# A change to a kernel

A Trainium2 kernel in raw Bass. Each change is traced through the code before it is run; then its result is given, and at the end why.

## The inputs

From the reference program:

~~~python
D_MODEL = 1024
BATCH = 1
SEQ = 1024
DEPTH = 1
D_MIX = D_MODEL
D_HGRN = D_MIX // 2
D_CONV = D_MIX - D_HGRN
HGRN_HEAD_DIM = 128
HGRN_HEADS = D_HGRN // HGRN_HEAD_DIM
CHUNK = 64
CONV_WIDTH = 31
CONV_PAD = CONV_WIDTH // 2
N_IN = 5 * D_HGRN + 2 * D_CONV
PEER_HEADS = 8
PEER_KEYS = 128
PEER_EXPERTS = PEER_KEYS * PEER_KEYS
PEER_TOPK = 16
PEER_DKEY = 256
PEER_HALF = PEER_DKEY // 2
PEER_BLOCK = 128
EPS = 1e-6
kernel_name = 'hgrn2_conformer_peer_hybrid_encoder'
_drawn_inputs = setup_inputs
def setup_inputs(seed: int = 0) -> dict:
    key = jax.random.key(seed)
    ks = jax.random.split(key, 24)
    nrm = jax.random.normal
    f32 = jnp.float32
    Dm = D_MODEL
    return {
        'x': nrm(ks[0], (BATCH, SEQ, Dm), f32),
        'c': nrm(ks[1], (BATCH, Dm), f32),
        'ada_w': nrm(ks[2], (DEPTH, Dm, 6 * Dm), f32) * (0.5 * Dm ** -0.5),
        'ada_b': nrm(ks[3], (DEPTH, 6 * Dm), f32) * 0.02,
        'norm_mix_g': 1.0 + 0.05 * nrm(ks[4], (DEPTH, Dm), f32),
        'w_in': nrm(ks[5], (DEPTH, Dm, N_IN), f32) * Dm ** -0.5,
        'lb_gamma_fwd': 0.1 * nrm(ks[6], (DEPTH + 1, D_HGRN), f32),
        'lb_gamma_bwd': 0.1 * nrm(ks[7], (DEPTH + 1, D_HGRN), f32),
        'hgrn_norm_g': 1.0 + 0.05 * nrm(ks[8], (DEPTH, D_HGRN), f32),
        'conv_w': nrm(ks[9], (DEPTH, CONV_WIDTH, D_CONV), f32) * CONV_WIDTH ** -0.5,
        'conv_b': 0.02 * nrm(ks[10], (DEPTH, D_CONV), f32),
        'conv_ln_g': 1.0 + 0.05 * nrm(ks[11], (DEPTH, D_CONV), f32),
        'conv_ln_b': 0.02 * nrm(ks[12], (DEPTH, D_CONV), f32),
        'w_out': nrm(ks[13], (DEPTH, D_MIX, Dm), f32) * D_MIX ** -0.5,
        'norm_ffn_g': 1.0 + 0.05 * nrm(ks[14], (DEPTH, Dm), f32),
        'peer_wq': nrm(ks[15], (DEPTH, Dm, PEER_HEADS * PEER_DKEY), f32) * Dm ** -0.5,
        'peer_keys1': nrm(ks[16], (DEPTH, PEER_KEYS, PEER_HALF), f32) * PEER_HALF ** -0.5,
        'peer_keys2': nrm(ks[17], (DEPTH, PEER_KEYS, PEER_HALF), f32) * PEER_HALF ** -0.5,
        'peer_u': nrm(ks[18], (DEPTH, PEER_EXPERTS, Dm), f32) * Dm ** -0.5,
        'peer_v': nrm(ks[19], (DEPTH, PEER_EXPERTS, Dm), f32),
        'final_ada_w': nrm(ks[20], (Dm, 2 * Dm), f32) * (0.5 * Dm ** -0.5),
        'final_ada_b': 0.02 * nrm(ks[21], (2 * Dm,), f32),
        'final_norm_g': 1.0 + 0.05 * nrm(ks[22], (Dm,), f32),
    }
def setup_inputs(seed=0):
    import zlib
    import numpy as np
    out = dict(_drawn_inputs(seed))
    spreads = {}
    factors = {'norm_mix_g': 2.798,
     'lb_gamma_fwd': 8.0,
     'lb_gamma_bwd': 8.0,
     'hgrn_norm_g': 3.813,
     'conv_b': 16.163,
     'conv_ln_g': 11.946,
     'conv_ln_b': 29.683,
     'norm_ffn_g': 3.073}
    for name, (base, spread) in spreads.items():
        noise = np.random.default_rng([zlib.crc32(name.encode()), seed]).standard_normal(out[name].shape)
        drawn = base * np.exp(spread * noise) if base else spread * noise
        out[name] = __import__('jax').numpy.asarray(drawn.astype(out[name].dtype))
    for name, factor in factors.items():
        out[name] = (out[name] * factor).astype(out[name].dtype)
    return out
~~~

## The kernel

This version passes the check below. Parts that the changes do not touch are left out, as marked.

~~~python
from contextlib import ExitStack
import numpy as np
import concourse.bass as bass
from concourse import mybir
F32 = mybir.dt.float32
BF16 = mybir.dt.bfloat16
F32R = mybir.dt.float32r
U32 = mybir.dt.uint32
I32 = mybir.dt.int32
ALU = mybir.AluOpType
ACT = mybir.ActivationFunctionType
AX = mybir.AxisListType
P = 128
T = 1024
D = 1024
DC = D // P
HALF = 512
HEADS = 4
CHUNK = 64
# ... lines 20 to 33 left out
NB = T // P
WT = 32
EPS = 1e-6
LOWEST = -3.0e38
COL = {}
# ... lines 39 to 45 left out
KB = 1024
BASE = 16512
R0 = BASE
F0 = BASE + 128 * KB
# ... lines 50 to 53 left out
def two(ap):
    return ap.rearrange("p (h t) -> p h t", h=2)
def rev(ap, back):
    return ap[:, ::-1] if back else ap
def constants(nc, m, io, sem):
    dma = sem("cols_in")
    with nc.Block() as block:
        @block.sync
        def _(sp):
            sp.dma_start(m.cols[:, :], io["cols"]).then_inc(dma, 16)
            sp.dma_start(m.keysT[:, :, :], io["keysT"]).then_inc(dma, 16)
            sp.wait_ge(dma, 32)
# ... lines 66 to 71 stand in the diff
            pool.memset(m.mask[:, :, :], 1)
            pool.drain()
            pool.affine_select(out=m.ident[:, :], in_=m.ident[:, :], compare_op=ALU.not_equal, fill=1.0,
# ... lines 75 to 85 left out
def step1(nc, m, io, sem):
    at = m.at
# ... lines 88 to 90 left out
    sq = at("s1_sq", [P, 2, T], F32, F0 + 32 * KB)
    r = at("s1_r", [P, T], F32, F0 + 48 * KB)
    raw = at("s1_raw", [P, 2, T], F32, F0 + 40 * KB)
    lbt = at("s1_lbt", [P, 8, HEADS], F32, F0 + 61 * KB)
    col = m.col
    ctx = ExitStack()
    with ctx:
        ps_mod = ctx.enter_context(nc.psum_tensor("s1_mod", [P, 2 * DC], F32))
        ps_row = [ctx.enter_context(nc.psum_tensor(f"s1_row{v}", [P, D], F32)) for v in range(2)]
        ps_ss = ctx.enter_context(nc.psum_tensor("s1_ss", [P, T], F32))
        x_in = [sem(f"s1_x_in{k}") for k in range(DC)]
        ada_in = [sem(f"s1_ada_in{k}") for k in range(4)]
        cact_done, sq_ready, sq_used = sem("s1_cact"), sem("s1_sq_r"), sem("s1_sq_u")
        row_ready, row_taken = sem("s1_row_r"), sem("s1_row_t")
        ss_ready, inv_ready, r_ready, mod_ready = sem("s1_ss"), sem("s1_inv"), sem("s1_r_s"), sem("s1_mod_r")
# ... lines 106 to 109 left out
        def _(sp):
            for k in range(DC):
                sp.dma_start(x[:, k, :], io["xT"][k]).then_inc(x_in[k], 16)
            for n in range(4):
                v, ks = n // 2, slice(n % 2 * 4, n % 2 * 4 + 4)
                sp.dma_start(ada[:, v, ks, :], io["ada"][v][:, ks, :]).then_inc(ada_in[n], 16)
            sp.wait_ge(sq_used, DC)
            for n in range(2):
                sp.dma_start(raw[:, n, :], io["w_in"][n].rearrange("p k m -> p (k m)")).then_inc(w_in[n], 16)
        @block.scalar
        def _(act):
            act.activation(m.cact[:, :], col("c"), ACT.Silu).then_inc(cact_done, 1)
            for k in range(DC):
                act.wait_ge(x_in[k], 16)
                if k >= 2:
                    act.wait_ge(sq_used, k - 1)
                act.activation(sq[:, k % 2, :], x[:, k, :], ACT.Square).then_inc(sq_ready, 1)
# ... lines 127 to 129 left out
            act.activation(r[:, :], r[:, :], ACT.Sqrt).then_inc(r_ready, 1)
# ... lines 131 to 147 left out
        def _(pe):
# ... lines 149 to 155 left out
            mm2.then_inc(ss_ready, 1)
# ... lines 157 to 173 left out
        def _(dve):
# ... lines 175 to 182 left out
            dve.wait_ge(ss_ready, 1)
            dve.tensor_scalar(r[:, :], ps_ss[:, :], 1.0 / D, EPS, ALU.mult, ALU.add)
            dve.drain()
            dve.reciprocal(r[:, :], r[:, :]).then_inc(inv_ready, 1)
# ... lines 187 to 203 left out
            dve.scalar_tensor_tensor(m.mods[:, 1, :], m.mods[:, 1, :], 1.0, col("g_mix"), ALU.add, ALU.mult)
            dve.drain()
            def remainder(k):
                dve.wait_ge(hi_ready, k + 1)
                dve.tensor_tensor(m.hn_lo[:, :, k, :], two(x[:, k, :]), m.hn_hi[:, :, k, :].bitcast(F32), ALU.subtract)
            for k in range(DC):
                dve.tensor_scalar(x[:, k, :], x[:, k, :], m.mods[:, 1, k:k + 1],
                                  m.mods[:, 0, k:k + 1], ALU.mult, ALU.add).then_inc(y_ready, 1)
                if k >= 2:
# ... lines 213 to 221 stand in the diff
    def begin(self, pe):
        for s in range(2):
            pe.sem_inc(self.arrived[s], 16)
        for count, start in ((self.rounded, 2), (self.split, 4), (self.used, 2)):
            pe.sem_inc(count, start)
    def load(self, sp, pair, s, src):
        sp.wait_ge(self.split, pair * 2 + s + 1)
        sp.dma_start(self.raw[s][:, :, :], src).then_inc(self.arrived[s], 16)
    def round(self, act, pair, s):
        act.wait_ge(self.arrived[s], pair * 16 + 16)
        act.wait_ge(self.used, pair * 2 + s + 1)
        act.activation(self.hi[s][:, :, :], self.raw[s][:, :, :], ACT.Copy).then_inc(self.rounded, 1)
    def remainder(self, pool, pair, s):
        pool.wait_ge(self.rounded, pair * 2 + s + 1)
        pool.tensor_tensor(self.lo[s][:, :, :], self.raw[s][:, :, :], self.hi[s][:, :, :].bitcast(F32),
# ... lines 237 to 251 stand in the diff
    h.low = [m.at(f"head_low{d}", [P, T], F32, F0 + W * d) for d in range(2)]
    h.kk = [m.at(f"head_k{d}", [P, T], F32, F0 + W * (2 + d)) for d in range(2)]
    h.q, h.vT = (m.at(f"head_{n}", [P, T], F32, F0 + W * k) for n, k in (("q", 4), ("vT", 5)))
    return h
def step2(nc, m, io, sem):
    at, col = m.at, m.col
    A_SLOTS, A_PER = 5, 12
    head0 = m.head
    f = F0 + 28 * KB
# ... lines 261 to 265 left out
    e = R0 + 80 * KB
    ada = at("s2_ada", [P, A_SLOTS, D], F32, e)
    vec = at("s2_vec", [P, 6, D], F32, e + 20 * KB)
# ... lines 269 to 275 stand in the diff
        sig_ready, glu_done = sem("s2_sig_r"), sem("s2_glu")
        conv_done, mu_ready, d_ready, sq_ready, sq_used = (sem(f"s2_{n}") for n in ("conv", "mu", "d", "sqr", "squ"))
        var_ready, inv_ready, r_ready, xr, stored = (sem(f"s2_{n}") for n in ("var", "inv", "r_s", "xr", "out"))
# ... lines 279 to 281 left out
        evac = sem("s2_evac")
        H0 = 2 * CONV_C
        block = ctx.enter_context(nc.Block())
        @block.sync
        def _(sp):
# ... lines 287 to 289 left out
            def rows(items):
                for n in items:
# ... lines 292 to 294 left out
                    sp.dma_start(ada[:, n % A_SLOTS, :], io["ada"][2 + v][:, k, :]).then_inc(ada_in[n % A_SLOTS], 16)
# ... lines 296 to 303 left out
        def _(act):
            def sigmoid(c):
                act.wait_ge(w.used, c * 2 + 3)
                act.wait_ge(glu_done, c + 1)
                act.activation(sig[:, :], ps[0][:, :], ACT.Sigmoid).then_inc(sig_ready, 1)
            def take(n):
                act.wait_ge(w.used, H0 + n + 3)
# ... lines 311 to 318 left out
                act.drain().then_inc(evac, 1)
            def take_row(v):
                act.wait_ge(row_ready, v + 1)
                act.activation(vec[0:1, v, :], (ps_mu, ps_var)[v % 2][0:1, :], ACT.Copy).then_inc(row_taken, 1)
            act.sem_inc(sig_ready, 1)
# ... lines 324 to 342 left out
            for c in range(CONV_C):
                act.wait_ge(xr, c + 1)
                lg, lb = COL["ln_g"][0] + c, COL["ln_b"][0] + c
                act.activation(acc[:, c, :], acc[:, c, :], ACT.Silu, scale=m.cols[:, lg:lg + 1],
                               bias=m.cols[:, lb:lb + 1])
# ... lines 348 to 356 left out
        def _(pe):
# ... lines 358 to 400 left out
            for c in range(CONV_C):
                pe.wait_ge(sq_ready, c + 1)
# ... lines 403 to 408 left out
        def _(dve):
            dve.sem_inc(glu_done, 1)
# ... lines 411 to 413 left out
            bias = m.cols[:, COL["conv_b"][0]:COL["conv_b"][1]]
            for c in range(CONV_C):
                dve.wait_ge(sig_ready, c + 2)
                dve.wait_ge(w.used, c * 2 + 4)
                dve.tensor_tensor(hp[:, PAD:PAD + T], ps[1][:, :], sig[:, :], ALU.mult).then_inc(glu_done, 1)
# ... lines 419 to 439 left out
            dve.reciprocal(r[:, :], r[:, :]).then_inc(inv_ready, 1)
# ... lines 441 to 443 left out
def step3(nc, m, io, sem):
    at = m.at
    W = 4 * KB
# ... lines 447 to 456 left out
    st = [at(f"s3_st{d}", [P, NB, P], F32, e + 16 * KB + W * d) for d in range(2)]
    kt = [at(f"s3_kt{d}", [P, NB, P], F32, e + 24 * KB + W * d) for d in range(2)]
    sq = at("s3_sq", [P, T], F32, e + 24 * KB)
    r = at("s3_r", [P, T], F32, e + 41 * KB)
    dec = at("s3_dec", [P, 2, NCH], F32, e + 32 * KB)
# ... lines 462 to 469 stand in the diff
        k_ready = [sem(f"s3_k_r{d}") for d in range(2)]
        log_ready = [sem(f"s3_log{d}") for d in range(2)]
# ... lines 472 to 476 left out
        q_ready, v_ready, g_ready = sem("s3_q_r"), sem("s3_v_r"), sem("s3_g_r")
        v_turned, vtok_ready = sem("s3_vturn"), sem("s3_vtok_r")
# ... lines 479 to 485 stand in the diff
        def allowed(quad, d):
            t0 = quad // 2 * CHUNK + (quad % 2 * 32 if d == 0 else 0)
            t1 = quad // 2 * CHUNK + (CHUNK if d == 0 else quad % 2 * 32 + 32)
            return slice(32 * quad, 32 * quad + 32), t0, t1
        def place(part, d, odd, i):
            first = odd if d == 0 else 1 - odd
# ... lines 492 to 498 stand in the diff
        def _(sp):
            with sp.Fori(1, NT // 2) as n:
                for s in range(2):
# ... lines 502 to 515 stand in the diff
            pool.drain()
            pool.memset(reset[:, 0::CHUNK], 0.0)
            for d in range(2):
                pool.memset(st[d][:, :, :], 0.0)
                pool.memset(state[d][:, 0, :], 0.0)
            pool.drain().then_inc(const, 1)
# ... lines 522 to 531 stand in the diff
                n = tile_of(kind, h)
                if 0 in ks:
                    w.ready(pe, n // 2, n % 2)
                    if n >= 2:
                        pe.wait_ge(evac, n - 1)
                mm = project(pe, ps[n % 2], w.hi[n % 2], w.lo[n % 2], m.hn_hi, m.hn_lo, ks)
                if DC - 1 in ks:
                    mm.then_inc(w.used, 1)
# ... lines 540 to 542 left out
            def recurrence(h):
                count = [0, 0]
                def batch(i, make):
                    b = i % 2
                    if 9 * h + count[b]:
                        pe.wait_ge(pm_used[b], 9 * h + count[b])
# ... lines 549 to 551 left out
                    mm.then_inc(pm_ready[b], 1)
                pe.wait_ge(v_ready, h + 1)
                if h:
                    pe.wait_ge(o_copied, h)
                    pe.wait_ge(sq_ready, h)
# ... lines 557 to 587 left out
                for b in range(2):
                    pe.wait_ge(pm_used[b], 9 * h + 8)
# ... lines 590 to 597 left out
                mm.then_inc(o_ready, 1)
            def sums(h):
                pe.wait_ge(sq_ready, h + 1)
                for b in range(2):
                    pe.matmul(pm[b][:, :], m.ones[:, :], sq[:, b * HALF:(b + 1) * HALF],
                              start=True, stop=True).then_inc(pm_ready[b], 1)
            w.begin(pe)
            project_tiles(1, "ff", "fb", "q")
            for h in range(HEADS):
                recurrence(h)
                if h + 2 < HEADS:
                    project_tiles(h + 2, "ff")
                    sums(h)
                    project_tiles(h + 2, "fb", "q")
# ... lines 612 to 618 stand in the diff
                if n < NT + 2:
                    w.round(act, n // 2, n % 2)
            def forget(h, d):
                n = tile_of(("ff", "fb")[d], h)
                act.wait_ge(w.used, n + 3)
                if h:
                    act.wait_ge(factors[d], h)
                act.activation(low[d][:, :], ps[n % 2][:, :], ACT.Sigmoid)
                act.activation(kk[d][:, :], ps[n % 2][:, :], ACT.Sigmoid, scale=-1.0)
                act.drain().then_inc(k_ready[d], 1)
                act.sem_inc(evac, 1)
                round_tile(n + 2)
            def query(h):
                n = tile_of("q", h)
                act.wait_ge(w.used, n + 3)
# ... lines 634 to 637 left out
                act.sem_inc(evac, 1)
                round_tile(n + 2)
            def value(h):
                n = tile_of("v", h)
                act.wait_ge(w.used, n + 3)
# ... lines 643 to 646 left out
                act.sem_inc(evac, 1)
                round_tile(n + 2)
            def gate(h):
                n = tile_of("g", h)
                act.wait_ge(w.used, n + 3)
# ... lines 652 to 655 left out
                act.sem_inc(evac, 1)
                round_tile(n + 2)
            def power(h, d):
                act.wait_ge(prep[d], h + 1)
                last = CHUNK - 1 if d == 0 else 0
                act.activation(ku[d][:, :], ku[d][:, :], ACT.Exp).then_inc(ku_power[d], 1)
                act.activation(kr[d][:, :], qr[d][:, :], ACT.Exp, scale=-1.0)
                act.activation(dec[:, d, :], qe[d][:, last::CHUNK], ACT.Exp)
                act.drain()
                act.activation(qr[d][:, :], qr[d][:, :], ACT.Exp)
                act.activation(qe[d][:, :], qe[d][:, :], ACT.Exp)
                act.drain().then_inc(powers[d], 1)
            def root_of(h):
# ... lines 669 to 674 stand in the diff
                                   bias=m.lb[:, d, h:h + 1])
                    act.drain().then_inc(log_ready[d], 1)
            for made in (*k_ready, q_ready, v_ready):
                act.sem_inc(made, 1)
# ... lines 679 to 681 left out
            for h in range(HEADS):
# ... lines 683 to 692 left out
                for d in range(2):
                    for half in range(2):
                        act.wait_ge(pm_ready[half], 9 * h + d + 1)
                        act.activation(kt[d][:, 4 * half:4 * half + 4, :],
                                       pm[half][:, :].rearrange("p (b v) -> p b v", b=4), ACT.Copy)
                        act.drain().then_inc(pm_used[half], 1)
                if h:
                    act.wait_ge(done, h)
                    act.dma_start(m.mix[h - 1], o[:, :]).then_inc(stored, 16)
                if nxt:
                    if h + 2 < HEADS:
                        value(h + 1)
                    logs(h + 1)
                gate(h)
# ... lines 707 to 724 stand in the diff
        @block.vector
        def _(dve):
            chunks = lambda ap: ap.rearrange("p (n c) -> p n c", c=CHUNK)
            def prepare(h):
                for d in range(2):
                    mid, last = (CHUNK // 2 - 1, CHUNK - 1) if d == 0 else (CHUNK // 2, 0)
                    dve.wait_ge(k_ready[d], h + 1)
                    dve.tensor_scalar(kk[d][:, :], kk[d][:, :], m.omlb[:, d, h:h + 1], None, ALU.mult)
                    if h:
                        dve.wait_ge(o_ready, h)
# ... lines 735 to 737 left out
                    dve.tensor_tensor_scan(rev(qe[d][:, :], d), reset[:, :], rev(low[d][:, :], d), 0.0,
                                           ALU.mult, ALU.add)
                    dve.drain()
                    b = chunks(qe[d][:, :])
                    spread = lambda i: b[:, :, i:i + 1].broadcast_to([P, NCH, CHUNK])
                    dve.tensor_tensor(chunks(qr[d][:, :]), b, spread(mid), ALU.subtract)
# ... lines 744 to 752 stand in the diff
                gain = COL["g_hgrn"][0] + h
                dve.scalar_tensor_tensor(o[:, :], o[:, :], m.cols[:, gain:gain + 1], g[:, :], ALU.mult, ALU.mult)
                dve.drain().then_inc(done, 1)
            prepare(0)
            for h in range(HEADS):
# ... lines 758 to 768 left out
                for d in range(2):
                    for half in range(2):
                        dve.wait_ge(pm_ready[half], 9 * h + 3 + d)
# ... lines 772 to 776 left out
                        dve.drain().then_inc(pm_used[half], 1)
                for part in range(4):
                    for odd in range(2):
                        dve.wait_ge(pm_ready[odd], 9 * h + 5 + part)
                    for j in range(4):
                        for d in range(2):
                            n = 4 * part + j
                            c = NCH - 1 - n if d else n
                            if n < NCH - 1:
                                slot = 2 * d + j // 2
                                dve.scalar_tensor_tensor(state[d][:, n + 1, :], state[d][:, n, :], dec[:, d, c:c + 1],
                                                         pm[c % 2][:, slot * P:(slot + 1) * P], ALU.mult, ALU.add)
# ... lines 789 to 794 stand in the diff
                dve.tensor_copy(o[:, :], po[:, :])
# ... lines 796 to 828 stand in the diff
            for k in range(DC):
                sp.wait_ge(h1_ready, k + 1)
                sp.dma_start(m.h1[k], h1[:, k, :]).then_inc(stored, 16)
# ... lines 832 to 845 stand in the diff
                   .then_inc(y_hi, 1)
        @block.gpsimd
# ... lines 848 to 851 left out
        def _(pe):
            def sums(k):
                pe.wait_ge(sq_ready, k + 1)
                for h in range(2):
                    mm = pe.matmul(ps_ss[:, h * HALF:(h + 1) * HALF], m.ones[:, :],
# ... lines 857 to 869 stand in the diff
        def _(dve):
            for k in range(DC):
                dve.wait_ge(w.used, k + 3)
# ... lines 873 to 883 stand in the diff
                                         m.hn_hi[:, :, k, :].bitcast(F32), ALU.add, ALU.subtract)
            for k in range(DC):
                dve.scalar_tensor_tensor(y[:, k, :], h1[:, k, :], m.mods[:, 4, k:k + 1], r[:, :], ALU.mult, ALU.mult)\
                   .then_inc(xn_ready, 1)
                if k >= 2:
# ... lines 889 to 901 stand in the diff
        stored = [sem(f"s5_stored{s}") for s in range(2)]
        block = ctx.enter_context(nc.Block())
        @block.sync
        def _(sp):
            with sp.Fori(1, PH) as h:
                for s in range(2):
                    w.load(sp, h, s, io["wq"][bass.ds(h * 2 + s, 1)].rearrange("a p k m -> p (a k) m"))
# ... lines 909 to 921 left out
        def _(pe):
            w.begin(pe)
            pe.sem_inc(q_ready, 2)
            with pe.Fori(0, PH) as h:
                for s in range(2):
                    w.ready(pe, h, s)
                    pe.wait_ge(q_ready, h * 2 + s + 1)
                    project(pe, ps[s], w.hi[s], w.lo[s], m.hn_hi, m.hn_lo, halves=(0,)).then_inc(w.used, 1)
# ... lines 930 to 933 left out
        def _(act):
            def query(h, s, again=True):
                act.wait_ge(w.used, h * 2 + s + 3)
                if again:
                    act.wait_ge(sc_made, h * 2 + s - 1)
                act.activation(q[s][:, :], ps[s][:, :], ACT.Copy).then_inc(q_ready, 1)
            def store(h, s):
                act.wait_ge(sc_taken, h * 2 + s + 3)
                act.dma_start(m.scores[0:SPARSE, :, bass.ds(h * 2 + s, 1), :].rearrange("b p c k -> p (b c) k"),
                              sc[:, s, :, :]).then_inc(stored[s], 16)
# ... lines 944 to 960 left out
            for s in range(2):
                act.wait_ge(stored[s], 16 * PH)
# ... lines 963 to 978 left out
class Picks:
    def __init__(self, m, at, s):
        def buffer(name, shape, dt=F32):
            t = m.at(f"pk{s}_{name}", shape, dt, self.end)
            self.end += -(-int(np.prod(shape[1:])) * 4 // 32) * 32
            return t
        self.end = at
        self.val = buffer("val", [P, 2 * PH, TOPK])
        self.key = buffer("key", [P, 2 * PH, TOPK], U32)
        self.rep = [buffer(f"rep{s}", [P, KEYS]) for s in range(2)]
        self.cand = buffer("cand", [P, CANDS])
        self.cand2 = buffer("cand2", [P, CANDS])
        self.best = buffer("best", [P, PH, TOPK])
        self.place = buffer("place", [P, PH, TOPK], U32)
# ... lines 993 to 1009 left out
        at = 0
# ... lines 1011 to 1068 left out
def step6(nc, m, io, sem):
    at = m.at
# ... lines 1071 to 1119 left out
    ctx = ExitStack()
    with ctx:
# ... lines 1122 to 1124 left out
        py = ctx.enter_context(nc.psum_tensor("s6_py", [P, D], F32))
# ... lines 1126 to 1350 left out
        def _(act):
# ... lines 1352 to 1396 left out
            def third_parts(a, r):
# ... lines 1398 to 1402 left out
                for i in range(8):
                    q, t = divmod(i, 2)
                    o = act.activation(hotw[n % 2][2][:, q, :, t], hot1[n % 2][:, q, :, t], ACT.Copy,
                                       scale=rest[:, 1, 8 * r + i:8 * r + i + 1])
# ... lines 1407 to 1648 left out
def step8(nc, m, io, sem):
    at, y = m.at, m.y
    h1 = m.h1_back
    sq = at("s8_sq", [P, 2, T], F32, R0)
    r = at("s8_r", [P, T], F32, R0 + 8 * KB)
    ctx = ExitStack()
    with ctx:
        ps_ss = ctx.enter_context(nc.psum_tensor("s8_ss", [P, T], F32))
        h2_ready, sq_ready, sq_used, ss_ready, inv, root, xn_ready, done, stored = (
            sem(f"s8_{n}") for n in ("h2", "sqr", "squ", "ss", "inv", "root", "xn", "done", "st"))
        block = ctx.enter_context(nc.Block())
        @block.sync
        def _(sp):
            for k in range(DC):
                sp.wait_ge(done, k + 1)
                sp.dma_start(two(io["out"][k]), y[:, :, k, :]).then_inc(stored, 16)
            sp.wait_ge(stored, 16 * DC)
        @block.scalar
        def _(act):
            for k in range(DC):
# ... lines 1669 to 1671 left out
                act.activation(two(sq[:, k % 2, :]), y[:, :, k, :], ACT.Square).then_inc(sq_ready, 1)
            act.wait_ge(inv, 1)
            act.activation(r[:, :], r[:, :], ACT.Sqrt).then_inc(root, 1)
            for k in range(DC):
                act.wait_ge(xn_ready, k + 1)
                act.activation(y[:, :, k, :], y[:, :, k, :], ACT.Identity, scale=m.mods[:, 7, k:k + 1],
                               bias=m.mods[:, 6, k:k + 1]).then_inc(done, 1)
        @block.tensor
        def _(pe):
            for k in range(DC):
                pe.wait_ge(sq_ready, k + 1)
# ... lines 1683 to 1686 left out
            pe.drain().then_inc(ss_ready, 1)
        @block.vector
        def _(dve):
            for k in range(DC):
                dve.scalar_tensor_tensor(y[:, :, k, :], y[:, :, k, :], m.mods[:, 5, k:k + 1], two(h1[:, k, :]), ALU.mult,
                                         ALU.add).then_inc(h2_ready, 1)
            dve.wait_ge(ss_ready, 1)
            dve.tensor_scalar(r[:, :], ps_ss[:, :], 1.0 / D, EPS, ALU.mult, ALU.add)
            dve.drain()
            dve.reciprocal(r[:, :], r[:, :]).then_inc(inv, 1)
            dve.wait_ge(root, 1)
            for k in range(DC):
                dve.tensor_tensor(y[:, :, k, :], y[:, :, k, :], two(r[:, :]), ALU.mult).then_inc(xn_ready, 1)
STEPS = (step1, step2, step3, step4, step5, step6, step8)
def encoder_layer(nc, io, out, steps=7, scratch="Internal"):
    m = Mem()
    m.at = lambda name, shape, dt, off: nc.alloc_sbuf_tensor_at(name, shape, dt, offset=off)
    m.arena = nc.alloc_sbuf_tensor("arena", [P, (C0 + CB - BASE) // 4], F32)
    free = C0
    def constant(name, shape, dt=F32):
        nonlocal free
        t = m.at(name, shape, dt, free)
        free += -(-int(np.prod(shape[1:])) * 4 // 32) * 32
        assert free <= C0 + CB
        return t
    m.cols = constant("cols", [P, NCOL])
    m.ident = constant("ident", [P, P])
    m.ones = constant("ones", [P, P])
    m.iota = constant("iota", [P, KEYS])
    m.mask = constant("mask", [P, 2, P], I32)
    m.keysT = constant("keysT", [P, 2, KEYS])
# ... lines 1718 to 1723 stand in the diff
    m.hn_lo = m.at("hn_lo", [P, 2, DC, HALF], F32R, R0 + 32 * KB)
    m.w_hi = [m.at(f"w_hi{s}", [P, DC, P], F32R, R0 + 64 * KB + s * 8 * KB) for s in range(2)]
    m.w_lo = [m.at(f"w_lo{s}", [P, DC, P], F32R, R0 + 68 * KB + s * 8 * KB) for s in range(2)]
    m.head = head_inputs(m)
    m.picks = [Picks(m, R0 + 104 * KB + 4608 * s, s) for s in range(MADE_PICKS)]
    m.h1_back = m.at("h1_back", [P, DC, T], F32, F0)
    m.y = m.at("y", [P, 2, DC, HALF], F32, R0 + 48 * KB)
    m.col = lambda name: m.cols[:, COL[name][0]:COL[name][1]]
    dram = lambda name, shape: nc.dram_tensor(name, shape, F32, kind=scratch).ap()
    m.mix = dram("s_mix", [2 * HEADS, P, T])
# ... lines 1734 to 1737 left out
    for n, step in enumerate((constants,) + STEPS[:steps]):
        sems = []
        def sem(name):
            sems.append(nc.alloc_semaphore(name))
            return sems[-1]
        step(nc, m, io if n < 7 else {**io, "out": out}, sem)
        nc.clear_and_free_semaphores(sems)
        nc.all_engine_barrier()
def kernel(**inputs):
# ... lines 1747 to 1750 left out
    io = {k: nc.dram_tensor(f"in_{k}", v.shape, mybir.dt.from_np(v.dtype), kind="ExternalInput").ap()
# ... lines 1752 to 1757 left out
def layouts(inputs):
# ... lines 1759 to 1765 left out
    first = {"ff": ff, "fb": fb, "q": q, "v": i, "g": g}
# ... lines 1767 to 1779 left out
        "w_out": tiles(a["w_out"][0]),
# ... lines 1781 to 1788 left out
~~~

## The check

Each version is built for the chip and then run in the instruction-level simulator with its race detector on. The run must end, and the outputs must be finite and agree with the reference within bounds. A version can fail by a data race, a semaphore race, a deadlock, NaN or inf, wrong values, a read of memory that it has not written, or a refusal by the build. The simulator fills memory that was never written with NaN and refuses most reads of bytes that still belong to an earlier tile.

## Change 1, to the kernel above

~~~diff
--- before.py
+++ after.py
@@ -66,6 +66,7 @@
         @block.gpsimd
         def _(pool):
             pool.memset(m.ones[:, :], 1.0)
+            pool.memset(m.eps[:, :], EPS)
             pool.memset(m.ident[:, :], 0.0)
             pool.iota(m.iota[:, :], [[1, KEYS]], base=0, channel_multiplier=0,
                       allow_small_or_imprecise_dtypes=True)
@@ -213,9 +214,11 @@
                     remainder(k - 2)
             for k in range(DC - 2, DC):
                 remainder(k)
+def raw_weights(m, name, raw_at):
+    return [m.at(f"{name}_raw{s}", [P, DC, P], F32, raw_at + s * 4 * KB) for s in range(2)]
 class Weights:
-    def __init__(self, m, sem, name, raw_at):
-        self.raw = [m.at(f"{name}_raw{s}", [P, DC, P], F32, raw_at + s * 4 * KB) for s in range(2)]
+    def __init__(self, m, sem, name, raw):
+        self.raw = raw
         self.hi, self.lo = m.w_hi, m.w_lo
         self.arrived = [sem(f"{name}_arrived{s}") for s in range(2)]
         self.rounded, self.split, self.used = sem(f"{name}_rounded"), sem(f"{name}_split"), sem(f"{name}_used")
@@ -237,15 +240,15 @@
                            ALU.subtract).then_inc(self.split, 1)
     def ready(self, pe, pair, s):
         pe.wait_ge(self.split, pair * 2 + s + 3)
-def project(pe, out, w_hi, w_lo, x_hi, x_lo, ks=range(DC), halves=range(2)):
+def project(pe, out, w_hi, w_lo, x_hi, x_lo, ks=range(DC), halves=range(2), first=0, last=DC - 1):
     for k in ks:
         for h in halves:
             c = slice(h * HALF, (h + 1) * HALF)
-            pe.matmul(out[:, c], w_hi[:, k, :], x_hi[:, h, k, :], start=(k == 0), stop=False)
+            pe.matmul(out[:, c], w_hi[:, k, :], x_hi[:, h, k, :], start=(k == first), stop=False)
             pe.matmul(out[:, c], w_hi[:, k, :], x_lo[:, h, k, :], start=False, stop=False)
         for h in halves:
             c = slice(h * HALF, (h + 1) * HALF)
-            mm = pe.matmul(out[:, c], w_lo[:, k, :], x_hi[:, h, k, :], start=False, stop=(k == DC - 1))
+            mm = pe.matmul(out[:, c], w_lo[:, k, :], x_hi[:, h, k, :], start=False, stop=(k == last))
     return mm
 def head_inputs(m):
     h, W = Mem(), 4 * KB
@@ -269,7 +272,7 @@
     sq = [at(f"s2_sq{s}", [P, T], F32, (e + 44 * KB, f + 38 * KB)[s]) for s in range(2)]
     ctx = ExitStack()
     with ctx:
-        w = Weights(m, sem, "s2w", f + 30 * KB)
+        w = Weights(m, sem, "s2w", raw_weights(m, "s2w", f + 30 * KB))
         ps = [ctx.enter_context(nc.psum_tensor(f"s2_ps{s}", [P, T], F32)) for s in range(2)]
         ps_mu = ctx.enter_context(nc.psum_tensor("s2_mu", [P, T], F32))
         ps_var = ctx.enter_context(nc.psum_tensor("s2_var", [P, T], F32))
@@ -462,8 +465,9 @@
     g = at("s3_g", [P, T], F32, f[6])
     ctx = ExitStack()
     with ctx:
-        w = Weights(m, sem, "s3w", e + 33 * KB)
-        ps = [ctx.enter_context(nc.psum_tensor(f"s3_ps{s}", [P, T], F32)) for s in range(2)]
+        w = Weights(m, sem, "s3w", raw_weights(m, "s3w", e + 33 * KB))
+        m.hold = ExitStack()
+        ps = m.ps = [m.hold.enter_context(nc.psum_tensor(f"s3_ps{s}", [P, T], F32)) for s in range(2)]
         po = ctx.enter_context(nc.psum_tensor("s3_po", [P, T], F32))
         pm = [ctx.enter_context(nc.psum_tensor(f"s3_pm{s}", [P, HALF], F32)) for s in range(2)]
         const, evac = sem("s3_const"), sem("s3_evac")
@@ -479,7 +483,9 @@
         pm_ready = [sem(f"s3_pm_r{s}") for s in range(2)]
         pm_used = [sem(f"s3_pm_u{s}") for s in range(2)]
         o_ready, o_copied, sq_ready = sem("s3_o_r"), sem("s3_o_c"), sem("s3_sq_r")
-        mix_hi, mix_lo = sem("s3_mix_hi"), sem("s3_mix_lo")
+        mix_hi, lo_pool, lo_dve, mixed = sem("s3_mix_hi"), sem("s3_lo_pool"), sem("s3_lo_dve"), sem("s3_mixed")
+        mix_in = [sem(f"s3_mix_in{i}") for i in range(2 * HEADS - 1)]
+        next_in = sem("s3_next_in")
         inv, root, done, stored = sem("s3_inv"), sem("s3_root"), sem("s3_done"), sem("s3_stored")
         block = ctx.enter_context(nc.Block())
         W0, NT = 2 * CONV_C + MADE, len(HEAD_TILES) - MADE
@@ -492,7 +498,9 @@
             n = 4 * part + 2 * i + first
             return n, (NCH - 1 - n if d else n)
         FROM_DRAM = [HEADS + c for c in range(CONV_C)] + list(range(HEADS - 1))
-        raw = [x[:, :, :].rearrange("p k m -> p (k m)") for x in w.raw]
+        raw = [at(f"s3_mix{i}", [P, T], F32, f[n]) for i, n in enumerate((0, 1, 2, 3, 4, 5, 9))]
+        next_w = m.next_w = [at(f"s3_next_w{i}", [P, DC, P], F32, f[12 + i]) for i in range(2)]
+        next_x = m.next_x = at("s3_next_x", [P, 2, T], F32, f[10])
         def tile_of(kind, h):
             return HEAD_TILES.index((kind, h)) - MADE
         @block.sync
@@ -502,14 +510,17 @@
                     w.load(sp, n, s, io["w_in"][bass.ds(n * 2 + W0 + s, 1)].rearrange("a p k m -> p (a k) m"))
             for s in range(2):
                 w.load(sp, NT // 2, s, io["w_out"][s])
+            for b in range(2):
+                sp.wait_ge(pm_ready[b], 9 * (HEADS - 1) + 4)
             for i, k in enumerate(FROM_DRAM):
-                if i < 2:
-                    sp.wait_ge(w.split, NT + i + 3)
-                else:
-                    sp.wait_ge(mix_lo, i - 1)
                 if k < HEADS:
                     sp.wait_ge(stored, 16 * (k + 1))
-                sp.dma_start(raw[i % 2], m.mix[k]).then_inc(w.arrived[i % 2], 16)
+                sp.dma_start(raw[i][:, :], m.mix[k]).then_inc(mix_in[i], 16)
+            sp.wait_ge(o_ready, HEADS)
+            for i in range(2):
+                sp.dma_start(next_x[:, i, :], io["xT"][i]).then_inc(next_in, 16)
+                sp.dma_start(next_w[i][:, :, :], io["w_out"][2 + i]).then_inc(next_in, 16)
+            sp.wait_ge(next_in, 64)
         @block.gpsimd
         def _(pool):
             pool.memset(reset[:, :], 1.0)
@@ -522,10 +533,11 @@
             with pool.Fori(1, NT // 2 + 1) as n:
                 for s in range(2):
                     w.remainder(pool, n, s)
-            for i, k in enumerate(FROM_DRAM + [HEADS - 1]):
-                pool.wait_ge(mix_hi, i + 1)
-                pool.tensor_tensor(m.hn_lo[:, :, k, :], two(raw[i % 2] if i < len(FROM_DRAM) else o[:, :]),
-                                   m.hn_hi[:, :, k, :].bitcast(F32), ALU.subtract).then_inc(mix_lo, 1)
+            for i, k in enumerate(FROM_DRAM):
+                if i % 2 == 0:
+                    pool.wait_ge(mix_hi, i + 1)
+                    pool.tensor_tensor(m.hn_lo[:, :, k, :], two(raw[i][:, :]), m.hn_hi[:, :, k, :].bitcast(F32),
+                                       ALU.subtract).then_inc(lo_pool, 1)
         @block.tensor
         def _(pe):
             def project_part(kind, h, ks):
@@ -612,7 +624,26 @@
                 else:
                     if h + 2 == HEADS:
                         project_tiles(h + 1, "v")
-                    sums(h)
+                        sums(h)
+            def mix_part(k):
+                for n in range(2):
+                    mm = project(pe, ps[n], w.hi[n], w.lo[n], m.hn_hi, m.hn_lo, (k,), first=FROM_DRAM[0], last=HEADS - 1)
+                return mm
+            for n in range(2):
+                w.ready(pe, NT // 2, n)
+            pe.wait_ge(evac, NT)
+            for i, k in enumerate(FROM_DRAM):
+                if i % 2 == 0:
+                    pe.wait_ge(lo_pool, i // 2 + 1)
+                else:
+                    pe.wait_ge(lo_dve, i // 2 + 1)
+                mix_part(k)
+                if i == 0:
+                    sums(HEADS - 1)
+            pe.wait_ge(lo_dve, len(FROM_DRAM) // 2 + 1)
+            mix_part(HEADS - 1)
+            pe.drain().then_inc(mixed, 1)
+            pe.wait_ge(mixed, 1)
         @block.scalar
         def _(act):
             def round_tile(n):
@@ -669,6 +700,16 @@
                 act.wait_ge(inv, h + 1)
                 act.activation(r[:, :], r[:, :], ACT.Sqrt)
                 act.drain().then_inc(root, 1)
+            def last_root():
+                for b in range(2):
+                    act.wait_ge(pm_ready[b], 9 * HEADS)
+                    act.activation(r[:, b * HALF:(b + 1) * HALF], pm[b][:, :], ACT.Sqrt, scale=1.0 / P,
+                                   bias=m.eps[:, 0:1])
+                act.drain().then_inc(root, 1)
+            def square_of(h):
+                act.wait_ge(o_copied, h + 1)
+                act.activation(sq[:, :], o[:, :], ACT.Square)
+                act.drain().then_inc(sq_ready, 1)
             def logs(h):
                 for d in range(2):
                     act.activation(low[d][:, :], low[d][:, :], ACT.Ln, scale=m.omlb[:, d, h:h + 1],
@@ -707,18 +748,16 @@
                 if not nxt:
                     act.wait_ge(w.used, NT + 2)
                     for i, k in enumerate(FROM_DRAM):
-                        act.wait_ge(w.arrived[i % 2], 16 * (NT // 2 + i // 2 + 2))
-                        act.activation(m.hn_hi[:, :, k, :], two(raw[i % 2]), ACT.Copy).then_inc(mix_hi, 1)
-                act.wait_ge(o_copied, h + 1)
-                act.activation(sq[:, :], o[:, :], ACT.Square)
-                act.drain().then_inc(sq_ready, 1)
+                        act.wait_ge(mix_in[i], 16)
+                        act.activation(m.hn_hi[:, :, k, :], two(raw[i][:, :]), ACT.Copy).then_inc(mix_hi, 1)
+                square_of(h)
                 if nxt:
                     power(h + 1, 0)
                     if h + 2 == HEADS:
                         value(h + 1)
                 if nxt:
                     power(h + 1, 1)
-            root_of(HEADS - 1)
+            last_root()
             act.wait_ge(done, HEADS)
             act.activation(m.hn_hi[:, :, HEADS - 1, :], two(o[:, :]), ACT.Copy).then_inc(mix_hi, 1)
             act.wait_ge(stored, 16 * (HEADS - 1))
@@ -744,9 +783,14 @@
                     dve.tensor_tensor(chunks(ku[d][:, :]), spread(last), b, ALU.subtract)
                     dve.drain().then_inc(prep[d], 1)
             def finish(h):
-                dve.reciprocal(r[:, :], r[:, :])
-                dve.drain().then_inc(inv, 1)
-                dve.wait_ge(root, h + 1)
+                if h + 1 < HEADS:
+                    dve.reciprocal(r[:, :], r[:, :])
+                    dve.drain().then_inc(inv, 1)
+                    dve.wait_ge(root, h + 1)
+                else:
+                    dve.wait_ge(root, h + 1)
+                    dve.reciprocal(r[:, :], r[:, :])
+                    dve.drain()
                 dve.wait_ge(g_ready, h + 1)
                 dve.tensor_tensor(o[:, :], o[:, :], r[:, :], ALU.mult)
                 dve.drain()
@@ -789,6 +833,12 @@
                         dve.drain()
                     for odd in range(2):
                         dve.drain().then_inc(pm_used[odd], 1)
+                if h + 1 == HEADS:
+                    for i, k in enumerate(FROM_DRAM):
+                        if i % 2:
+                            dve.wait_ge(mix_hi, i + 1)
+                            dve.tensor_tensor(m.hn_lo[:, :, k, :], two(raw[i][:, :]), m.hn_hi[:, :, k, :].bitcast(F32),
+                                              ALU.subtract).then_inc(lo_dve, 1)
                 dve.wait_ge(o_ready, h + 1)
                 if h:
                     dve.wait_ge(stored, 16 * h)
@@ -796,33 +846,36 @@
                 dve.drain().then_inc(o_copied, 1)
                 if h + 1 < HEADS:
                     prepare(h + 1)
-                for b in range(2):
-                    dve.wait_ge(pm_ready[b], 9 * h + 9)
-                    dve.tensor_scalar(r[:, b * HALF:(b + 1) * HALF], pm[b][:, :], 1.0 / P, EPS, ALU.mult, ALU.add)
-                    dve.drain().then_inc(pm_used[b], 1)
+                    for b in range(2):
+                        dve.wait_ge(pm_ready[b], 9 * h + 9)
+                        dve.tensor_scalar(r[:, b * HALF:(b + 1) * HALF], pm[b][:, :], 1.0 / P, EPS, ALU.mult, ALU.add)
+                        dve.drain().then_inc(pm_used[b], 1)
             finish(HEADS - 1)
+            dve.wait_ge(mix_hi, len(FROM_DRAM) + 1)
+            dve.tensor_tensor(m.hn_lo[:, :, HEADS - 1, :], two(o[:, :]), m.hn_hi[:, :, HEADS - 1, :].bitcast(F32),
+                              ALU.subtract).then_inc(lo_dve, 1)
 def step4(nc, m, io, sem):
     at = m.at
     h1 = at("s4_h1", [P, DC, T], F32, F0)
-    x = at("s4_x", [P, 2, T], F32, F0 + 40 * KB)
+    x = m.next_x
     sq = at("s4_sq", [P, 2, T], F32, F0 + 56 * KB)
     y = at("s4_y", [P, DC, T], F32, R0 + 80 * KB)
     r = at("s4_r", [P, T], F32, F0 + 64 * KB)
     ctx = ExitStack()
     with ctx:
-        w = Weights(m, sem, "s4w", F0 + 48 * KB)
-        ps = [ctx.enter_context(nc.psum_tensor(f"s4_ps{s}", [P, T], F32)) for s in range(2)]
+        w = Weights(m, sem, "s4w", m.next_w)
+        ps = m.ps
         ps_ss = ctx.enter_context(nc.psum_tensor("s4_ss", [P, T], F32))
         x_in = [sem(f"s4_x_in{s}") for s in range(2)]
         h1_ready, sq_ready, sq_used = (sem(f"s4_{n}") for n in ("h1r", "sqr", "squ"))
-        ss_ready, inv, root, xn_ready, y_hi, stored = (sem(f"s4_{n}") for n in ("ss", "inv", "root", "xn", "yhi", "st"))
+        ss_ready, root, xn_ready, y_hi, stored = (sem(f"s4_{n}") for n in ("ss", "root", "xn", "yhi", "st"))
         block = ctx.enter_context(nc.Block())
         @block.sync
         def _(sp):
-            for k in range(DC):
-                if k >= 2:
+            for k in range(2, DC):
+                if k >= 4:
                     w.load(sp, k // 2, k % 2, io["w_out"][k])
-                    sp.wait_ge(h1_ready, k - 1)
+                sp.wait_ge(h1_ready, k - 1)
                 sp.dma_start(x[:, k % 2, :], io["xT"][k]).then_inc(x_in[k % 2], 16)
             for s in range(2):
                 w.load(sp, DC // 2, s, io["wq"][s])
@@ -832,14 +885,17 @@
             sp.wait_ge(stored, 16 * DC)
         @block.scalar
         def _(act):
+            w.round(act, 1, 0)
+            w.round(act, 1, 1)
             for k in range(DC):
-                w.round(act, (k + 2) // 2, k % 2)
+                if k >= 2:
+                    w.round(act, (k + 2) // 2, k % 2)
                 act.wait_ge(h1_ready, k + 1)
                 if k >= 2:
                     act.wait_ge(sq_used, k - 1)
                 act.activation(sq[:, k % 2, :], h1[:, k, :], ACT.Square).then_inc(sq_ready, 1)
-            act.wait_ge(inv, 1)
-            act.activation(r[:, :], r[:, :], ACT.Sqrt).then_inc(root, 1)
+            act.wait_ge(ss_ready, 1)
+            act.activation(r[:, :], ps_ss[:, :], ACT.Sqrt, scale=1.0 / D, bias=m.eps[:, 0:1]).then_inc(root, 1)
             for k in range(DC):
                 act.wait_ge(xn_ready, k + 1)
                 act.activation(m.hn_hi[:, :, k, :], two(y[:, k, :]), ACT.Identity, bias=m.mods[:, 3, k:k + 1])\
@@ -857,13 +913,17 @@
                                    sq[:, k % 2, h * HALF:(h + 1) * HALF], start=(k == 0), stop=(k == DC - 1))
                 mm.then_inc(sq_used, 1)
             w.begin(pe)
-            for k in range(DC):
+            pe.sem_inc(w.used, 2)
+            for s in range(2):
+                pe.sem_inc(w.arrived[s], 16)
+                pe.sem_inc(x_in[s], 16)
+            for k in range(2, DC):
                 w.ready(pe, k // 2, k % 2)
-                if k >= 2:
-                    pe.wait_ge(h1_ready, k - 1)
+                pe.wait_ge(h1_ready, k - 1)
                 project(pe, ps[k % 2], w.hi[k % 2], w.lo[k % 2], m.hn_hi, m.hn_lo).then_inc(w.used, 1)
-                if k:
-                    sums(k - 1)
+                if k == 2:
+                    sums(0)
+                sums(k - 1)
             sums(DC - 1)
             pe.drain().then_inc(ss_ready, 1)
         @block.vector
@@ -873,11 +933,9 @@
                 dve.wait_ge(x_in[k % 2], 16 * (k // 2 + 1))
                 dve.scalar_tensor_tensor(h1[:, k, :], ps[k % 2][:, :], m.mods[:, 2, k:k + 1], x[:, k % 2, :],
                                          ALU.mult, ALU.add).then_inc(h1_ready, 1)
-            dve.wait_ge(ss_ready, 1)
-            dve.tensor_scalar(r[:, :], ps_ss[:, :], 1.0 / D, EPS, ALU.mult, ALU.add)
+            dve.wait_ge(root, 1)
+            dve.reciprocal(r[:, :], r[:, :])
             dve.drain()
-            dve.reciprocal(r[:, :], r[:, :]).then_inc(inv, 1)
-            dve.wait_ge(root, 1)
             def remainder(k):
                 dve.wait_ge(y_hi, k + 1)
                 dve.scalar_tensor_tensor(m.hn_lo[:, :, k, :], two(y[:, k, :]), m.mods[:, 3, k:k + 1],
@@ -889,13 +947,14 @@
                     remainder(k - 2)
             for k in range(DC - 2, DC):
                 remainder(k)
+    m.hold.close()
 def step5(nc, m, io, sem):
     at = m.at
     q = [at(f"s5_q{s}", [P, HALF], F32, F0 + s * 4 * KB) for s in range(2)]
     sc = at("s5_sc", [P, 2, SPARSE, KEYS], F32, F0 + 8 * KB)
     ctx = ExitStack()
     with ctx:
-        w = Weights(m, sem, "s5w", F0 + 16 * KB)
+        w = Weights(m, sem, "s5w", raw_weights(m, "s5w", F0 + 16 * KB))
         ps = [ctx.enter_context(nc.psum_tensor(f"s5_ps{s}", [P, HALF], F32)) for s in range(2)]
         pk = [ctx.enter_context(nc.psum_tensor(f"s5_pk{s}", [P, HALF], F32)) for s in range(2)]
         q_ready, sc_made, sc_taken = (sem(f"s5_{n}") for n in ("qr", "scm", "sct"))
@@ -1718,6 +1777,7 @@
     m.mods = constant("mods", [P, 8, DC])
     m.cact = constant("cact", [P, DC])
     m.turn = constant("turn", [P, P], F32R)
+    m.eps = constant("eps", [P, 1])
     m.lb = constant("lb", [P, 2, HEADS])
     m.omlb = constant("omlb", [P, 2, HEADS])
     m.hn_hi = m.at("hn_hi", [P, 2, DC, HALF], F32R, R0)
~~~

### Trace

1. The diff in order.
- Constants: Pool memsets the new `m.eps`.
- `Weights` takes ready-made raw buffers from `raw_weights`; `project` gains `first` and `last`.
- Step 2 only passes its raw buffers differently.
- Step 3: `ps` moves to `m.hold`. New are `lo_pool`, `lo_dve`, `mixed`, seven `mix_in`, `next_in`; seven `raw` buffers at f[0..5] and f[9]; `next_x` at f[10], `next_w` at f[12] and f[13].
- Step 3 SP loads the mix rows early, then prefetches step 4's x and weights. Pool does even remainders and DVE odd ones plus the last. PE accumulates output tiles 0 and 1. ACT gets `last_root`; `finish` changes for head 3.
- Step 4: starts with tiles 0 and 1 already in `ps`; `inv` goes; `m.hold.close()` at the end.
- Step 5: passes raw buffers. The encoder allocates `m.eps`.

2. Is `m.eps` written before it is read? `pool.memset(m.eps[:, :], EPS)` covers [P, 1] in the first step, and `nc.all_engine_barrier()` separates it from steps 3 and 4. The allocation adds 32 bytes per partition under an assert whose CB is left out; the growth is small. A [P, 1] bias on ACT with a PSUM input is legal.

3. PSUM: `ps` holds 2 x 2 banks, `po` 2, `pm` 2, making 8. Step 3's `ctx` releases `pm` and `po`, entered after `ps`, so the release is stack-ordered. Step 4 needs 4 + 2 = 6. `ps_ss` closes before `m.hold.close()`, so step 5 starts with all banks free.

4. Do the early mix loads overwrite live data? SP waits `pm_ready[b]` >= 9*3+4 = 31, the score batches of head 3. Per head, batches 1-2 feed `kt`, 3-4 are drained by DVE as scores, 5-8 update the state. `forget` already rewrites `low` and `kk` after `factors[d]`, so nothing that outlives the factors may alias them. `vT` is transposed and `q` multiplied before the scores need them. PE's completed score matmuls carry those orders to SP. What f[9] and f[10..13] held is in omitted lines; f[9] is written after 31, and f[10..13] only after `o_ready` >= 4, when the recurrence's PE reads are over. The printed lines show no live owner.

5. Offsets: old step 4 had x at F0+40 KB and raw weights at F0+48 KB. `next_x` at f[10] is 8 KB and `next_w` 4 KB each at f[12], f[13]. With 4 KB slots these are the same places, clear of `h1` (F0 to F0+32 KB) and `sq` at F0+56 KB.

6. Mix rows: FROM_DRAM = 4,5,6,7,0,1,2, seven entries, matching seven buffers and semaphores. For k=0,1,2 SP waits `stored` 16, 32, 48. DVE's `dve.wait_ge(stored, 16 * h)` holds back the next `o`, so stores do not overlap on that semaphore. Each `mix_in[i]` has one DMA. ACT writes `hn_hi` only after `w.used` >= NT+2, meaning every head projection has read the old chunks.

7. Remainders: Pool takes i=0,2,4,6, giving `lo_pool` 1..4; DVE takes i=1,3,5, giving `lo_dve` 1..3, then 4 for the last. PE waits i//2+1, and len//2+1 = 4 at the end. Every wait on `mix_hi` is for i+1, raised by ACT alone in order, reaching 8 after `o` is copied. DVE's last read follows `mix_hi` >= 8 and its own drained `done`. Each of these semaphores has one raising engine.

8. Can DVE's new wait before `o_ready` deadlock? DVE needs `mix_hi` 6. ACT needs `done` 3 (`finish(2)`), `gate(3)` and the SP loads. PE supplies the last gate projection in the recurrence, whose `pm_used` waits are met by ACT's `kt` copies and DVE's work up to its state loop, already complete at the new code. ACT finishes all seven copies before `square_of(3)`. DVE then copies `o`, ACT squares, and PE's `sums(3)` follows the first mix part, which of the remainder counts needs only `lo_pool` 1. `last_root` waits `pm_ready` 36, which `sums` supplies. The chain has no cycle.

9. Weights for the mix: after raw tile t the split count is t+3, starting from 4. `w.ready(pe, NT // 2, n)` asks NT+n+3, tiles NT and NT+1, which Pool's loop to NT//2 inclusive makes. `evac` rises once per tile, so NT frees both `ps` tiles.

10. Accumulation: `start=(k == first)` with first 4 opens each half, a separate 2 KiB bank, as the Trainium skill's PSUM page describes for `first_mm`. Later k are adds. `sums(3)` touches only `pm` banks, reopened after `pm_used` 35. The last part, k=3, stops the group; `mixed` follows a drain.

11. `last_root` computes sqrt(sum/P + eps), then `finish(3)` takes the reciprocal after `root` >= 4 (three from `root_of`, one here). The order swap is mathematically the same. Removing the last `pm_used` increment and `inv` strands nothing printed: no later batch asks for 36 there. `r` is rewritten after `done` 3 has ended `finish(2)`.

12. Prefetch: all four DMAs raise `next_in` and only the total 64 is waited, so no partial count can mislead.

13. Step 4 counts: `begin` gives `used` 2, then +2 = 4; `arrived` 16+16 = 32; `x_in` 16. ACT's rounds of tiles 2 and 3 ask `arrived` 32 and `used` 3, 4: met. `rounded` goes 3, 4; `split` 5, 6 (Pool's loop is omitted, but its method asks 3 first). DVE k=0,1 ask `used` 3, 4 and `x_in` 16. PE k=2 asks `split` 5 and `h1_ready` 1, so `ps[0]` has been read.

14. Can an x DMA meet DVE's first `x_in` wait? It follows `h1_ready` 1 or 2, which itself follows that wait. Likewise the load of tile 4 waits `split` 5, after ACT passed `arrived` 32. Increments are ordered.

15. Middle trip k=4: SP loads tile 4, then waits `h1_ready` 3 before x[0]. ACT k=2 rounds tile 4 at `arrived` 48 and `used` 5, then squares. PE k=3 waits `split` 6, projects, then `sums(2)`; `sums(0)` and `sums(1)` came at k=2, their squares needing nothing from tile 4. Last, k=7: `h1_ready` 6, then `sums(6)` and `sums(7)`. ACT k=6,7 rounds the wq tiles after `used` 9, 10, as tiles 6 and 7 finish. Eight sums in order, no cycle.

16. Step 4's tail: ACT reads `ps_ss` after the drained `ss_ready`; DVE waits `root`, takes the reciprocal, drains, and uses `r`. No reader of `inv` remains in the printed lines.

17. No fault was found. The riskiest new access is the mix DMA into f[0..5] and f[9]; the wait on `pm_ready` 31 closes it for the printed buffers, with f[9]'s former owner unseen. The forecast is a pass, the residual risk being that layout.

Verdict before the run: it passes the check (chance of passing: 79 in 100).

### Result

The version passed the check. It also gave the right result on a Trainium2 chip.

## Why change 1 passed

A near version read memory that it had not written, or went out of bounds:

~~~text
RuntimeError: Attempt to read data for sbuf tensor s4w_raw0_4553 (id: 106) accessed memory that's potentially conflicting with
  - s3_next_w0_1850 (line 1760, 
~~~

From that version to this one (the hunks that bear on the fault; 3 others are left out):

~~~diff
--- before.py
+++ after.py
@@ -215,7 +215,9 @@
             for k in range(DC - 2, DC):
                 remainder(k)
+def raw_weights(m, name, raw_at):
+    return [m.at(f"{name}_raw{s}", [P, DC, P], F32, raw_at + s * 4 * KB) for s in range(2)]
 class Weights:
-    def __init__(self, m, sem, name, raw_at):
-        self.raw = [m.at(f"{name}_raw{s}", [P, DC, P], F32, raw_at + s * 4 * KB) for s in range(2)]
+    def __init__(self, m, sem, name, raw):
+        self.raw = raw
         self.hi, self.lo = m.w_hi, m.w_lo
         self.arrived = [sem(f"{name}_arrived{s}") for s in range(2)]
@@ -498,6 +500,6 @@
         FROM_DRAM = [HEADS + c for c in range(CONV_C)] + list(range(HEADS - 1))
         raw = [at(f"s3_mix{i}", [P, T], F32, f[n]) for i, n in enumerate((0, 1, 2, 3, 4, 5, 9))]
-        next_w = [at(f"s3_next_w{i}", [P, DC, P], F32, f[12 + i]) for i in range(2)]
-        next_x = [at(f"s3_next_x{i}", [P, T], F32, f[10 + i]) for i in range(2)]
+        next_w = m.next_w = [at(f"s3_next_w{i}", [P, DC, P], F32, f[12 + i]) for i in range(2)]
+        next_x = m.next_x = at("s3_next_x", [P, 2, T], F32, f[10])
         def tile_of(kind, h):
             return HEAD_TILES.index((kind, h)) - MADE
@@ -517,5 +519,5 @@
             sp.wait_ge(o_ready, HEADS)
             for i in range(2):
-                sp.dma_start(next_x[i][:, :], io["xT"][i]).then_inc(next_in, 16)
+                sp.dma_start(next_x[:, i, :], io["xT"][i]).then_inc(next_in, 16)
                 sp.dma_start(next_w[i][:, :, :], io["w_out"][2 + i]).then_inc(next_in, 16)
             sp.wait_ge(next_in, 64)
@@ -856,5 +858,5 @@
     at = m.at
     h1 = at("s4_h1", [P, DC, T], F32, F0)
-    x = at("s4_x", [P, 2, T], F32, F0 + 40 * KB)
+    x = m.next_x
     sq = at("s4_sq", [P, 2, T], F32, F0 + 56 * KB)
     y = at("s4_y", [P, DC, T], F32, R0 + 80 * KB)
@@ -862,5 +864,5 @@
     ctx = ExitStack()
     with ctx:
-        w = Weights(m, sem, "s4w", F0 + 48 * KB)
+        w = Weights(m, sem, "s4w", m.next_w)
         ps = m.ps
         ps_ss = ctx.enter_context(nc.psum_tensor("s4_ss", [P, T], F32))
~~~

The easiest place to break is the hand-over of prefetched data from the third step to the fourth. SP fills `next_w` and `next_x` there. The fourth step reads them without loading weight tiles 2 and 3 or its first two x rows: the added `pe.sem_inc(w.arrived[s], 16)` and `pe.sem_inc(x_in[s], 16)` stand in for those loads, on top of the 16 that `begin` already gives `arrived` for tiles 0 and 1.

It holds because both steps use the same tensor objects: `w = Weights(m, sem, "s4w", m.next_w)` and `x = m.next_x`. The order comes from `sp.wait_ge(next_in, 64)`, four DMAs of 16, and `nc.all_engine_barrier()`.

The near version made a new tensor instead: its `Weights` built `s4w_raw0` from `F0 + 48 * KB`, over the bytes written as `s3_next_w0`. The message names exactly that pair and refuses the read. The rule, from the check's text and the message: most reads under another name of bytes still belonging to an earlier tile are refused. Its `s4_x` against `s3_next_x0` and `s3_next_x1` would likely have met the same rule; not run.

That refusal concerns names. As the addresses match, a chip would likely find the same bytes; not run for the near version.

The trace in hindsight. The outcome was right, but no step tested the rule that the near version broke. Step 5 came closest: it matched the offsets ("these are the same places") without asking under which name the fourth step reads them. Step 13 recounts correctly: `used` 4, `arrived` 32, `x_in` 16.

Step 5 rested on the left-out definition of `f`; step 4 on left-out owners of f[9] to f[13]; step 8 on the unprinted last gate projection; step 11 on unprinted `root_of` calls; step 13 on Pool's unprinted loop. The pass shows no fault there in the simulator's run. Step 17 named the mix DMA as riskiest, whereas the near version's message points to the prefetch.

To carry over. When a step prefetches data for the next one, check that the reader uses the very tensor object that was written. Most reads of those bytes under a new name that has not itself been written are refused by this simulator, even where the offsets match.
